# Attention start-up reordered (context item, cached-key transpose, value-product banks and waits), plus earlier down-weight load and activation-table warm-up

A Trainium2 kernel in raw Bass, reviewed for correctness before it was run.

## The reference

~~~python
import math
import jax, jax.numpy as jnp
from jax import lax
import numpy as np
D_MODEL = 1024
BATCH = 1
SEQ = 128
DEPTH = 1
DEC_BATCH = 1
DEC_SEQ = 512
PAST_LEN = 128
GRID_W = 64
N_HEADS = 8
QK_DIM = 64
V_DIM = 2 * QK_DIM
QK_COLS = N_HEADS * 2 * QK_DIM
V_COLS = N_HEADS * V_DIM
AXIS_DIM = QK_DIM // 2
ROPE_BASE = 10000.0
CONV_W = D_MODEL
CONV_K = 3
N_GROUPS = 4
EXPERTS_PER_GROUP = 4
N_EXPERTS = N_GROUPS * EXPERTS_PER_GROUP
TOP_K = 2
D_EXPERT = 512
Q_BLOCK = 128
IN_COLS = 3 * CONV_W + 2 * QK_COLS + V_COLS + 2 * D_MODEL
EPS = 1e-6
kernel_name = "hybrid_diffusion_conv_diffattn_hmoe_step"
def rms_norm(x, g):
    xf = x.astype(jnp.float32)
    xf = xf * lax.rsqrt(jnp.mean(xf * xf, axis=-1, keepdims=True) + EPS)
    return xf.astype(x.dtype) * g
def short_conv3(u, w):
    up = jnp.pad(u, ((0, 0), (1, 1), (0, 0)))
    return w[0] * up[:, :-2] + w[1] * up[:, 1:-1] + w[2] * up[:, 2:]
def axial_rope(x):
    n_tok = x.shape[1]
    rows = n_tok // GRID_W
    pos_row = jnp.repeat(jnp.arange(rows, dtype=jnp.float32), GRID_W)
    pos_col = jnp.tile(jnp.arange(GRID_W, dtype=jnp.float32), rows)
    inv_freq = 1.0 / (ROPE_BASE ** (jnp.arange(0, AXIS_DIM, 2, dtype=jnp.float32) / AXIS_DIM))
    half = AXIS_DIM // 2
    def rot(xa, pos):
        ang = pos[:, None] * inv_freq[None, :]
        cos = jnp.cos(ang)[None, :, None, None, :].astype(xa.dtype)
        sin = jnp.sin(ang)[None, :, None, None, :].astype(xa.dtype)
        x1, x2 = xa[..., :half], xa[..., half:]
        return jnp.concatenate([x1 * cos - x2 * sin, x1 * sin + x2 * cos], axis=-1)
    return jnp.concatenate([rot(x[..., :AXIS_DIM], pos_row), rot(x[..., AXIS_DIM:], pos_col)], axis=-1)
def diff_attention(q, k, v, lam):
    b, lq = q.shape[0], q.shape[1]
    nblk = lq // Q_BLOCK
    scale = 1.0 / math.sqrt(QK_DIM)
    qb = q.reshape(b, nblk, Q_BLOCK, N_HEADS, 2, QK_DIM).transpose(1, 0, 2, 3, 4, 5)
    def one_block(qblk):
        s = jnp.einsum('bqhcd,bkhcd->bchqk', qblk, k).astype(jnp.float32) * scale
        p = jax.nn.softmax(s, axis=-1)
        a = p[:, 0] - lam * p[:, 1]
        return jnp.einsum('bhqk,bkhv->bqhv', a.astype(v.dtype), v)
    o = lax.map(one_block, qb)
    return o.transpose(1, 0, 2, 3, 4).reshape(b, lq, N_HEADS, V_DIM)
def hier_moe(h, w_grp, b_grp, w_exp, b_exp, w1, w3, w2):
    shp = h.shape
    t = h.reshape(-1, shp[-1])
    g_logit = (t @ w_grp + b_grp).astype(jnp.float32)
    g_prob = jax.nn.softmax(g_logit, axis=-1)
    _, g_idx = lax.top_k(g_logit, 1)
    g_p = jnp.take_along_axis(g_prob, g_idx, axis=-1)
    e_logit = (t @ w_exp + b_exp).astype(jnp.float32).reshape(-1, N_GROUPS, EXPERTS_PER_GROUP)
    e_sel = jnp.take_along_axis(e_logit, g_idx[:, :, None], axis=1)[:, 0]
    top_v, top_i = lax.top_k(e_sel, TOP_K)
    w_top = jax.nn.softmax(top_v, axis=-1) * g_p
    expert_id = g_idx * EXPERTS_PER_GROUP + top_i
    combine = jnp.sum(jax.nn.one_hot(expert_id, N_EXPERTS, dtype=jnp.float32) * w_top[..., None], axis=1)
    combine = combine.astype(t.dtype)
    y = jnp.zeros_like(t)
    for e in range(N_EXPERTS):
        he = jax.nn.silu(t @ w1[e]) * (t @ w3[e])
        y = y + combine[:, e:e + 1] * (he @ w2[e])
    return y.reshape(shp)
def layer_forward(x, mod, is_latent, ctx_k, ctx_v, lam, lam_init,
                  norm1_g, w_in, conv_w, w_conv_out, q_norm_g, k_norm_g, subln_g,
                  w_attn_out, w_o, norm2_g, w_grp, b_grp, w_exp, b_exp, w1, w3, w2):
    b, l = x.shape[0], x.shape[1]
    shift1, scale1, gate1, shift2, scale2, gate2 = jnp.split(mod, 6, axis=-1)
    h = rms_norm(x, norm1_g) * (1 + scale1) + shift1
    z = h @ w_in
    sizes = [CONV_W, CONV_W, CONV_W, QK_COLS, QK_COLS, V_COLS, D_MODEL]
    idx = list(np.cumsum(sizes))
    cb, cc, cx, q, k, v, gc, ga = jnp.split(z, idx, axis=-1)
    y_conv = (cb * short_conv3(cc * cx, conv_w)) @ w_conv_out
    q = rms_norm(q.reshape(b, l, N_HEADS, 2, QK_DIM), q_norm_g)
    k = rms_norm(k.reshape(b, l, N_HEADS, 2, QK_DIM), k_norm_g)
    v = v.reshape(b, l, N_HEADS, V_DIM)
    if is_latent:
        q = axial_rope(q)
        k_lat = axial_rope(k)
        k_all = jnp.concatenate([k_lat, ctx_k], axis=1)
        v_all = jnp.concatenate([v, ctx_v], axis=1)
    else:
        k_all, v_all = k, v
    o = diff_attention(q, k_all, v_all, lam)
    o = rms_norm(o, subln_g) * (1.0 - lam_init)
    y_attn = o.reshape(b, l, V_COLS) @ w_attn_out
    mixed = jax.nn.sigmoid(gc) * y_conv + jax.nn.sigmoid(ga) * y_attn
    x = x + gate1 * (mixed @ w_o)
    h2 = rms_norm(x, norm2_g) * (1 + scale2) + shift2
    x = x + gate2 * hier_moe(h2, w_grp, b_grp, w_exp, b_exp, w1, w3, w2)
    return x, k, v
def setup_inputs(seed: int = 0) -> dict:
    key = jax.random.key(seed)
    ks = jax.random.split(key, 32)
    f32 = jnp.float32
    def nrm(k, shape, scale=1.0):
        return jax.random.normal(k, shape, f32) * scale
    d = D_MODEL
    return {
        "x_prompt": nrm(ks[0], (BATCH, SEQ, d)),
        "x_sample": nrm(ks[1], (DEC_BATCH, DEC_SEQ, d)),
        "cache_k": nrm(ks[2], (DEC_BATCH, DEPTH, PAST_LEN, N_HEADS, 2, QK_DIM)),
        "cache_v": nrm(ks[3], (DEC_BATCH, DEPTH, PAST_LEN, N_HEADS, V_DIM)),
        "c": nrm(ks[4], (DEC_BATCH, d)),
        "c_ctx": nrm(ks[5], (d,)),
        "w_ada": nrm(ks[6], (DEPTH, d, 6 * d), d ** -0.5),
        "b_ada": nrm(ks[7], (DEPTH, 6 * d), 0.02),
        "norm1_g": 1.0 + nrm(ks[8], (DEPTH, d), 0.02),
        "w_in": nrm(ks[9], (DEPTH, d, IN_COLS), d ** -0.5),
        "conv_w": nrm(ks[10], (DEPTH, CONV_K, CONV_W), CONV_K ** -0.5),
        "w_conv_out": nrm(ks[11], (DEPTH, CONV_W, d), CONV_W ** -0.5),
        "q_norm_g": 1.0 + nrm(ks[12], (DEPTH, QK_DIM), 0.02),
        "k_norm_g": 1.0 + nrm(ks[13], (DEPTH, QK_DIM), 0.02),
        "lambda_q1": nrm(ks[14], (DEPTH, QK_DIM), 0.1),
        "lambda_k1": nrm(ks[15], (DEPTH, QK_DIM), 0.1),
        "lambda_q2": nrm(ks[16], (DEPTH, QK_DIM), 0.1),
        "lambda_k2": nrm(ks[17], (DEPTH, QK_DIM), 0.1),
        "subln_g": 1.0 + nrm(ks[18], (DEPTH, V_DIM), 0.02),
        "w_attn_out": nrm(ks[19], (DEPTH, V_COLS, d), V_COLS ** -0.5),
        "w_o": nrm(ks[20], (DEPTH, d, d), d ** -0.5),
        "norm2_g": 1.0 + nrm(ks[21], (DEPTH, d), 0.02),
        "w_grp": nrm(ks[22], (DEPTH, d, N_GROUPS), d ** -0.5),
        "b_grp": nrm(ks[23], (DEPTH, N_GROUPS), 0.01),
        "w_exp": nrm(ks[24], (DEPTH, d, N_EXPERTS), d ** -0.5),
        "b_exp": nrm(ks[25], (DEPTH, N_EXPERTS), 0.01),
        "w1": nrm(ks[26], (DEPTH, N_EXPERTS, d, D_EXPERT), d ** -0.5),
        "w3": nrm(ks[27], (DEPTH, N_EXPERTS, d, D_EXPERT), d ** -0.5),
        "w2": nrm(ks[28], (DEPTH, N_EXPERTS, D_EXPERT, d), D_EXPERT ** -0.5),
    }
def reference(x_prompt, x_sample, cache_k, cache_v, c, c_ctx,
              w_ada, b_ada, norm1_g, w_in, conv_w, w_conv_out, q_norm_g, k_norm_g,
              lambda_q1, lambda_k1, lambda_q2, lambda_k2, subln_g, w_attn_out, w_o,
              norm2_g, w_grp, b_grp, w_exp, b_exp, w1, w3, w2):
    xp = x_prompt
    xs = x_sample
    new_k_list = []
    new_v_list = []
    for l in range(DEPTH):
        lam_init = 0.8 - 0.6 * math.exp(-0.3 * l)
        lam = (jnp.exp(jnp.sum((lambda_q1[l] * lambda_k1[l]).astype(jnp.float32)))
               - jnp.exp(jnp.sum((lambda_q2[l] * lambda_k2[l]).astype(jnp.float32)))
               + lam_init)
        mod_ctx = (jax.nn.silu(c_ctx) @ w_ada[l] + b_ada[l])[None, None, :]
        mod_lat = (jax.nn.silu(c) @ w_ada[l] + b_ada[l])[:, None, :]
        shared = (norm1_g[l], w_in[l], conv_w[l], w_conv_out[l], q_norm_g[l], k_norm_g[l],
                  subln_g[l], w_attn_out[l], w_o[l], norm2_g[l], w_grp[l], b_grp[l],
                  w_exp[l], b_exp[l], w1[l], w3[l], w2[l])
        xp, k_ctx, v_ctx = layer_forward(xp, mod_ctx, False, None, None, lam, lam_init, *shared)
        new_k_list.append(k_ctx)
        new_v_list.append(v_ctx)
        xs, _, _ = layer_forward(xs, mod_lat, True, cache_k[:, l], cache_v[:, l], lam, lam_init, *shared)
    new_k = jnp.stack(new_k_list, axis=1)
    new_v = jnp.stack(new_v_list, axis=1)
    return (xp, xs, new_k, new_v)
_drawn_inputs = setup_inputs
def setup_inputs(seed=0):
    import zlib
    import numpy as np
    out = dict(_drawn_inputs(seed))
    spreads = {}
    factors = {'q_norm_g': 6.288,
     'k_norm_g': 2.826,
     'lambda_q1': 8.0,
     'lambda_q2': 4.457,
     'lambda_k2': 3.253,
     'subln_g': 13.319,
     'b_grp': 15.51,
     'b_exp': 14.283,
     'cache_k': 8.0,
     'cache_v': 8.0,
     'norm2_g': 3.943}
    for name, (base, spread) in spreads.items():
        noise = np.random.default_rng([zlib.crc32(name.encode()), seed]).standard_normal(out[name].shape)
        drawn = base * np.exp(spread * noise) if base else spread * noise
        out[name] = __import__('jax').numpy.asarray(drawn.astype(out[name].dtype))
    for name, factor in factors.items():
        out[name] = (out[name] * factor).astype(out[name].dtype)
    return out
~~~

## The kernel before

This version passed the check below.

Parts that the change does not touch are left out, as marked.

~~~python
import math
from contextlib import ExitStack
import numpy as np
import concourse.bass as bass
from concourse import mybir
P = 128
D = 1024
N_LAT = 512
N_CTX = 128
T = N_LAT + N_CTX
NT = T // P
CTX = NT - 1
KT = D // P
HEADS = 8
QK = 64
GROUP_HEADS = 4
GROUPS = HEADS // GROUP_HEADS
GW = GROUP_HEADS * P
KEYS = T
KCOLS = KEYS + N_CTX
EXPERTS = 16
EGROUPS = 4
PER_GROUP = EXPERTS // EGROUPS
FF = 512
SLOTS = 128
SLOT_BITS = 7
CHUNKS = T // SLOTS
CH = 4096
PAIR_ROWS = 1024
PAIRS_ALL = 2 * PAIR_ROWS
W_SLOTS = 4
ACT_TILES = 3
LANE = 64
LAST_PAIR = 5
ADA_PAIRS = [(0, 2), (1, 3), (4, 5), (6, 7), (8, 9), (10, 11)]
EPS = 1e-6
LAM_INIT = 0.8 - 0.6 * math.exp(0.0)
SM_SCALE = 1.0 / math.sqrt(QK)
BIG = 1e30
COL = {}
for _name, _n in (("b_ada", 48), ("g1", 8), ("g2", 8), ("conv", 24), ("subln", 1), ("cT", 16), ("tokid", NT)):
    COL[_name] = (sum(n for _, n in COL.values()), _n)
COLS = sum(n for _, n in COL.values())
ROW = {}
for _name, _n in (("qg", 64), ("kg", 64), ("lam", 256), ("b_route", 20), ("desc", 4), ("ebase", 16)):
    ROW[_name] = (sum(n for _, n in ROW.values()), _n)
ROWS = sum(n for _, n in ROW.values())
TIME = (0, 3, 1, 4, 2)
PAIR_TILES = ((3, 1), (4, 2))
PAIR_OFFSET = (64, 192)
V_AT = (0, 1, 2, 3, 5)
Q, K, V_ROUND = range(3)
def round_start(g, r):
    return 2 * NT * g + NT * r
def is_plain(z):
    return z < NT or z % NT == 0
FEATURES = [("cc", 0), ("cx", 0), ("cb", 0), ("cc", 1), ("cx", 1), ("cb", 1), ("gc", 0), ("gc", 1), ("cv", 0), ("cv", 1), ("ga", 0), ("ga", 1),
            ("at", 0), ("at", 1)]
FCHUNK = {name: j for j, name in enumerate(FEATURES)}
FJOBS = 2 * len(FEATURES)
PRODUCTS = ("p1", "p6", "p7", "p5", "p2", "p3", "p4")
BANKS = 6
HALF = T // 2
def product_done(q, name):
    return len(PRODUCTS) * q + PRODUCTS.index(name) + 1
def chunk_done(j):
    return product_done(2 * j + 1, PRODUCTS[-1])
def product_bank(q, name):
    return (product_done(q, name) - 1) % BANKS
def oT_step(q, step):
    j = len(PRODUCTS) * (q - 2 * FCHUNK[("cc", 1)]) + step
    return j if 0 <= j < 2 * NT else None
CTX_AT = 8
ITEMS = GROUP_HEADS * (NT - 1) + 1
def item(n):
    m = n % ITEMS
    return None if m == CTX_AT else divmod(m - (m > CTX_AT), NT - 1)
def long_items(n):
    return n - n // ITEMS - (n % ITEMS > CTX_AT)
def psum_jobs():
    def xT(k):
        return ("xT", k, "dve" if k % 2 == 0 else "act")
    def T(z):
        return [("qkT", z, "act")]
    def products(m, a, *inside):
        jobs = []
        for name in PRODUCTS:
            jobs.append(("prod", (m, a, name), "act" if name == "p1" else "dve"))
            for after, more in inside:
                if after == name:
                    jobs += more
        return jobs
    jobs = [("ada", 0, "act"), xT(1), ("adaT", 0, "dve"), xT(0), xT(3), ("ada", 1, "act"), xT(2), ("adaT", 1, "dve")]
    jobs += [xT(k) for k in (5, 4, 7, 6)]
    for g in range(GROUPS):
        z = round_start(g, Q)
        if g == 0:
            for zz in range(NT):
                jobs.append(("qk", zz, "dve"))
                if zz:
                    jobs += T(zz - 1)
            jobs.append(("ada", 2, "act"))
        else:
            jobs += [("qk", z, "dve")] + products(3, 0, ("p3", T(z))) + products(3, 1, ("p2", T(z + 1)))
        z = round_start(g, K)
        jobs.append(("qk", z, "dve"))
        if g == 0:
            jobs += T(z - 1) + [("adaT", 2, "dve")] + products(1, 0, ("p3", T(z))) + [("ada", 3, "act")]
            jobs += products(1, 1, ("p7", [("adaT", 3, "dve")]), ("p2", T(z + 1)))
        else:
            jobs += T(z - 3) + products(4, 0, ("p1", T(z - 2)), ("p5", T(z - 1)), ("p3", T(z)))
            jobs += products(4, 1, ("p2", T(z + 1)))
        jobs += [("vA", g, "act")] + T(z + 2)
        if g == 0:
            jobs.append(("ada", 4, "act"))
        jobs += products(3 * g + 2, 0, ("p1", T(z + 3)), ("p7", [("adaT", 4, "dve")] if g == 0 else []), ("p5", T(z + 4)))
        jobs.append(("kcT", g, "act"))
    for j in range(2 * NT):
        if j:
            jobs.append(("x2T", j - 1, "act"))
        if j >= 4 and j % 2 == 0:
            jobs.append(("rank", (j - 4) // 2, "dve"))
        jobs.append(("wo", j, "dve"))
        if j >= 2 and j % 2 == 0:
            jobs.append(("route", (j - 2) // 2, "dve"))
    last = NT - 1
    jobs += [("rank", last - 1, "dve"), ("x2T", 2 * last + 1, "act"), ("route", last, "dve"), ("rank", last, "dve")]
    return jobs + [("count", 0, "dve")]
JOBS = psum_jobs()
INDEX = {(kind, n): j for j, (kind, n, _) in enumerate(JOBS)}
EMPTIED = []
_count = {"dve": 0, "act": 0}
for _, _, _who in JOBS:
    _count[_who] += 1
    EMPTIED.append((_who, _count[_who]))
def job_bank(j):
    if j < INDEX[("qk", 0)]:
        return 2 * (j % 4)
    if j < INDEX[("wo", 0)]:
        return (j - INDEX[("qk", 0)]) % 8
    return 2 * ((j - INDEX[("wo", 0)]) % 4)
def banks_of(j):
    return {job_bank(j), job_bank(j) + 1} if j < INDEX[("qk", 0)] else {job_bank(j)}
FREED_BY = [sorted({max(i for i in range(j) if bank in banks_of(i)) for bank in banks_of(j) if any(bank in banks_of(i) for i in range(j))})
            for j in range(len(JOBS))]
PAIRS = 4
ORDER = [PER_GROUP * (k % EGROUPS) + k // EGROUPS for k in range(EXPERTS)]
XG = 4
def build(nc, io):
    f32, i32, u32 = mybir.dt.float32, mybir.dt.int32, mybir.dt.uint32
    ALU, ACT, AX = mybir.AluOpType, mybir.ActivationFunctionType, mybir.AxisListType.X
    mult, add, sub = ALU.mult, ALU.add, ALU.subtract
    with ExitStack() as ctx:
        def sb(name, cols, dt=f32, rows=P):
            return ctx.enter_context(nc.sbuf_tensor(name, [rows, cols], dt))
        def sem(name):
            return ctx.enter_context(nc.semaphore(name))
# ... lines 158 to 163 left out
        ident = sb("ident", P)
        ones = sb("ones", P)
        tri = sb("tri", P)
        silu_c = sb("silu_c", 16)
# ... lines 168 to 187 left out
        idxc = sb("slot_now", 4, u32)
        unused = sb("unused", 3)
        smc = sb("context_softmax_stats", 32)
        comb = sb("pair_weights", 2 * NT)
# ... lines 192 to 194 left out
        psum = ctx.enter_context(nc.psum_tensor("psum", [P, 4096], f32))
        def psum_at(off):
            return psum[:, off:off + 512]
        Z = 10240
# ... lines 199 to 227 left out
        u2, u3 = at(Z + 16640, HALF), at(Z + 16960, HALF)
        p1, c22 = ropeC[:, 0:HALF], ropeS[:, 0:HALF]
        gate1 = at(Z + 10240, 2048).rearrange("p (v n) -> p v n", v=2)
        t_wo = at(Z + 16256, 512)
# ... lines 232 to 303 left out
        s_ws, s_kept = sem("qkv_weight_sums_made"), sem("tile_rows_kept")
        s_vprod, s_vp1, s_vread = sem("value_product_done"), sem("value_first_copied"), sem("value_product_read")
        s_lastTp, s_lastT = sem("last_probs_transposed"), sem("last_probsT_copied")
        s_aTp, s_aT, s_pv, s_o = sem("probs_transposed"), sem("probsT_copied"), sem("pv_done"), sem("o_copied")
# ... lines 308 to 331 left out
        s_acc, s_put = [sem(f"rows_gathered{b}") for b in range(2)], [sem(f"rows_put_back{b}") for b in range(2)]
        s_wgu = [sem(f"gate_up_loaded{b}") for b in range(2)]
        s_wd = [sem(f"down_loaded{b}") for b in range(2)]
        s_ofx, s_ofw, s_ofy, s_ofst = sem("more_tokens_gathered"), sem("more_weights_loaded"), sem("more_rows_put"), sem("more_rows_confirmed")
        s_outx = sem("x2_stored")
        block = ctx.enter_context(nc.Block())
        def emptied(eng, j):
            who, count = EMPTIED[j]
            eng.wait_ge(s_emptied[who], count)
        def job_done(eng, kind, n):
            eng.wait_ge(s_job, INDEX[(kind, n)] + 1)
        def job_psum(kind, n):
            bank = 512 * job_bank(INDEX[(kind, n)])
            return psum[:, bank:bank + 512 * len(banks_of(INDEX[(kind, n)]))]
        def product_psum(q, name):
            bank = 512 * product_bank(q, name)
            return psum[:, bank:bank + HALF]
        def v_psum(name):
            bank = 3072 + 512 * (PRODUCTS.index(name) % 2)
            return psum[:, bank:bank + 256]
        def tile_tokens(block_, i):
            if i == 0:
                return block_.rearrange("p k (s t) -> p k s t", s=2)[:, :, :, 0:64]
            lo = (None, 64, 192, 384, 512)[i]
            return block_[:, :, lo:lo + P]
        def kept_count(z):
            return 4 * (z // NT - 1) + z % NT
        def kept(tile):
            return v_sb[:, V_AT[tile], :]
        def more_chunks(eng, body):
            eng.wait_ge(s_meta, 1)
            total = eng.value_load(meta[0:1, 32:33], min_val=0, max_val=EXPERTS * CHUNKS)
            with eng.If(total > 0):
                with eng.Fori(0, EXPERTS) as e:
                    count = eng.value_load(meta[0:1, bass.ds(e, 1)], min_val=0, max_val=T)
                    base = eng.value_load(meta[0:1, bass.ds(e + 16, 1)], min_val=0, max_val=EXPERTS * CHUNKS)
                    with eng.Fori(1, CHUNKS) as c:
# ... lines 369 to 371 left out
        def _(sp):
# ... lines 373 to 407 left out
            load_pair(4)
            job_done(sp, "prod", (1, 1, "p4"))
            load_round(1, Q)
            sp.wait_ge(s_vprod, len(PRODUCTS))
            load_round(1, K)
            job_done(sp, "prod", (3, 1, "p4"))
            load_round(1, V_ROUND)
            def mod_row(dst, r):
                return sp.dma_start(dst, rows_dram[8 * r:8 * (r + 1), :].rearrange("a b -> (a b)").unsqueeze(0).to_broadcast([P, D]))
            def load_feature(j):
# ... lines 418 to 420 left out
                if j == 0:
                    job_done(sp, "prod", (4, 1, "p4"))
                elif j == 1:
                    sp.wait_ge(s_vprod, len(PRODUCTS) * GROUPS)
                else:
                    sp.wait_ge(s_fp, chunk_done(j - 2))
# ... lines 427 to 444 left out
                mod_row(gate1[:, v, :], v).then_inc(s_g1rows, 16)
            sp.wait_ge(s_fp, chunk_done(FCHUNK[("at", 1)]))
            for lane, n in enumerate(ADA_PAIRS[LAST_PAIR]):
                sp.dma_start(late_slot[lane], chunk_src(("ada", n))).then_inc(s_latew, 16)
            def load_gate_up(e, b):
                for j, w in enumerate((io["w1"], io["w3"])):
                    sp.dma_start(gu_slot[2 * b + j].rearrange("p (k n) -> p k n", k=KT), up_src(w, e)).then_inc(s_wgu[b], 16)
            def load_down(e, b):
                sp.dma_start(down[b].rearrange("p (k n) -> p k n", k=4), down_src(e)).then_inc(s_wd[b], 16)
            for i in range(NT - 1):
                sp.wait_ge(s_x2, 2 * i + 2)
                sp.dma_start(io["y_sample"][P * i:P * (i + 1), :], x_sb[:, D * i:D * (i + 1)]).then_inc(s_outx, 16)
                sp.wait_ge(s_h2, i + 1)
                sp.dma_start(h2_dram[P * i:P * (i + 1), :], h2[:, i, :]).then_inc(s_h2out, 16)
            job_done(sp, "wo", 2 * NT - 1)
            load_gate_up(ORDER[0], 0)
            sp.wait_ge(s_h2, NT)
            sp.dma_start(h2_dram[P * CTX:P * NT, :], h2[:, CTX, :]).then_inc(s_h2out, 16)
            sp.wait_ge(s_xg[0], 16)
            sp.dma_start(io["y_prompt"], x_sb[:, D * CTX:D * NT]).then_inc(s_outx, 16)
            sp.wait_ge(s_late, 1)
            load_gate_up(ORDER[1], 1)
            load_down(ORDER[0], 0)
            emptied(sp, INDEX[("wo", 2 * NT - 1)])
            load_down(ORDER[1], 1)
            sp.wait_ge(s_h2out, 16 * NT)
            for k in range(1, EXPERTS):
                if k + 1 < EXPERTS:
                    sp.wait_ge(s_gu, k)
                    load_gate_up(ORDER[k + 1], (k + 1) % 2)
                if 2 <= k:
                    sp.wait_ge(s_d, 2 * k - 2)
                    load_down(ORDER[k], k % 2)
            def more(e, c, k):
                sp.wait_ge(s_d, k * 2 + 2 * EXPERTS)
                for j, w in enumerate((io["w1"], io["w3"])):
                    sp.dma_start(gu_slot[j].rearrange("p (k n) -> p k n", k=KT), up_src(w, e)).then_inc(s_ofw, 16)
                sp.dma_start(down[0].rearrange("p (k n) -> p k n", k=4), down_src(e)).then_inc(s_ofw, 16)
            more_chunks(sp, more)
            job = sp.value_load(meta[0:1, 32:33], min_val=0, max_val=EXPERTS * CHUNKS)
            sp.wait_ge(s_outx, 16 * NT)
# ... lines 486 to 493 left out
        def _(pool):
            steps = [0]
            def link(ins):
                steps[0] += 1
                ins.then_inc(s_pool, 1)
                pool.wait_ge(s_pool, steps[0])
            nc.gpsimd.memset(ones[:, :], 1.0).then_inc(s_const, 1)
            link(nc.gpsimd.memset(ident[:, :], 0.0))
            nc.gpsimd.affine_select(out=ident[:, :], in_=ident[:, :], compare_op=ALU.not_equal, fill=1.0, base=0,
# ... lines 503 to 518 left out
            def rope(z):
# ... lines 520 to 523 left out
                if zz == 0:
                    if g == 0:
                        job_done(pool, "ada", 1)
                    else:
                        emptied(pool, INDEX[("kcT", g - 1)])
                        pool.wait_ge(s_pv, ITEMS * g)
                    pool.dma_start(kc, io["cache_k"][:, GW * g:GW * (g + 1)]).then_inc(s_kc[g], 16)
# ... lines 531 to 551 left out
            for g in range(GROUPS):
                for r in (Q, K):
                    m = 3 * g + r + 1
                    for part in range(NT):
                        rope(round_start(g, r) + part)
                        if part < 4:
                            if part == 0 and m == 4:
                                pool.wait_ge(s_vprod, len(PRODUCTS))
                            if part == 0 and m == 5:
                                job_done(pool, "prod", (3, 1, "p4"))
                            round_sum(m, part)
                if g == 0:
                    job_done(pool, "prod", (1, 1, "p4"))
                    for step in range(4):
                        round_sum(3, step)
            for j in range(len(FEATURES)):
                if j == 0:
                    job_done(pool, "prod", (4, 1, "p4"))
                elif j == 1:
                    pool.wait_ge(s_vprod, len(PRODUCTS) * GROUPS)
                    pool.wait_ge(s_fp, product_done(0, "p1"))
                else:
                    pool.wait_ge(s_fp, chunk_done(j - 2))
                pool.wait_ge(s_fw[j % 2], 16 * (j // 2 + 1))
                for step in range(4):
                    weight_sum(raw_slot[j % 2], sum_slot[j % 2], step, s_fs, 4 * j)
            def gather(b, index, signal):
                nc.gpsimd.indirect_dma_start(xg[b], None, h2_dram, bass.IndirectOffsetOnAxis(ap=index, axis=0)).then_inc(signal, 16)
            def take_rows(b, lat, ctx_, signal):
                nc.gpsimd.indirect_dma_start(acc_lat[b], None, io["y_sample"], bass.IndirectOffsetOnAxis(ap=lat, axis=0),
# ... lines 582 to 641 left out
        def _(act):
            A = nc.scalar.activation
# ... lines 644 to 657 left out
            act.wait_ge(s_cols, 16)
            A(silu_c[:, :], col("cT"), ACT.Silu).then_inc(s_silu, 1)
            act.wait_ge(s_silu, 1)
            act.wait_ge(s_lanes, 1)
# ... lines 662 to 703 left out
            def first_copy(m, a):
                if (m, a) == (3, 0):
                    act.wait_ge(s_vread, 6)
                elif (m, a) != (1, 0):
                    emptied(act, INDEX[("prod", (m, 0, "p4") if a else (m - 1, 1, "p4"))])
                evict("prod", (m, a, "p1"), first_p, job_psum("prod", (m, a, "p1"))[:, 0:256])
            for g in range(GROUPS):
# ... lines 711 to 752 left out
                qkT_copy(z + 4)
                evict("kcT", g, kT[:, :, N_LAT:KEYS], job_psum("kcT", g)[:, 0:GW].rearrange("p (h t) -> p h t", h=GROUP_HEADS))
                def probs_T(n):
                    act.wait_ge(s_aTp, n + 1)
# ... lines 757 to 762 left out
                def exps(n, fifth):
# ... lines 764 to 766 left out
                    S = psum[:, 1536 * (n % 2):1536 * (n % 2 + 1)]
# ... lines 768 to 784 left out
                exps(start, False)
                emptied(act, INDEX[("prod", (3 * g + 2, 0, "p4"))])
                act.wait_ge(s_vprod, len(PRODUCTS) * g + 1)
                A(first_p, v_psum("p1"), ACT.Copy).then_inc(s_vp1, 1)
                exps(start + 1, False)
                exps(start + 2, False)
                act.wait_ge(s_vread, 6 * g + 5)
                act.dma_start(io["new_v"][:, GW * g:GW * (g + 1)], v_sb[:, 5, :]).then_inc(s_nv, 16)
                for m in range(2, ITEMS + 2):
# ... lines 794 to 814 left out
            def feature_job(q):
                kind, c = FEATURES[q // 2]
                n0 = 4 * c + q % 2
                act.wait_ge(s_fp, product_done(q, "p1"))
                if q:
                    act.wait_ge(s_fuse, q)
                A(p1, product_psum(q, "p1"), ACT.Copy).then_inc(s_fc, 1)
                oT_copies(q, range(0, 7))
                if kind in ("gc", "ga"):
# ... lines 824 to 847 left out
            A(g_exp, g_less, ACT.Exp)
            A(e_exp, e_less, ACT.Exp).then_inc(s_rexp, 1)
            def tokens_T(k):
                act.wait_ge(s_T, k + 1)
                A(xgT.rearrange("p k s -> p (k s)"), psum[:, 0:1024], ACT.Copy).then_inc(s_xgT, 1)
            def gate(k):
                act.wait_ge(s_gu, k + 1)
                A(sg, psum[:, 1024:1536], ACT.Silu).then_inc(s_sg, 1)
            def hidden_T(k):
                act.wait_ge(s_HT, k + 1)
                A(hhT.rearrange("p k s -> p (k s)"), psum[:, 2048:2560], ACT.Copy).then_inc(s_hhT, 1)
            act.wait_ge(s_late, 1)
            A(late_rows, late_psum, ACT.Copy).then_inc(s_late_rows, 1)
            tokens_T(0)
            act.wait_ge(s_late_packT, 1)
            A(late_rowsT, late_rows_psum[0:16, 0:P], ACT.Copy).then_inc(s_late_copied, 1)
            act.wait_ge(s_late_copied, 1)
            act.dma_start(rows_dram[48:64, :], late_rowsT).then_inc(s_late_out, 16)
            act.wait_ge(s_late_out, 16)
            for v in range(2):
                act.dma_start(gate2[:, v, :], rows_dram[48 + 8 * v:56 + 8 * v, :].rearrange("a b -> (a b)").unsqueeze(0)
                              .to_broadcast([P, D])).then_inc(s_g2rows, 16)
            gate(0)
            tokens_T(1)
            hidden_T(0)
            with act.Fori(1, EXPERTS - 1) as e:
                gate(e)
                tokens_T(e + 1)
                hidden_T(e)
            gate(EXPERTS - 1)
            hidden_T(EXPERTS - 1)
            def more(e, c, k):
                tokens_T(k + EXPERTS)
                gate(k + EXPERTS)
                hidden_T(k + EXPERTS)
            more_chunks(act, more)
        @block.vector
        def _(dve):
            V = nc.vector
# ... lines 887 to 903 left out
            def ada_copy(p):
                job_done(dve, "adaT", p)
                made = job_psum("adaT", p)[:, 0:512].rearrange("p (t l v) -> p l t v", t=4, v=2)
                for lane, n in enumerate(ADA_PAIRS[p]):
                    last = V.tensor_tensor(mod[:, 8 * n:8 * n + 8].rearrange("p (n v) -> p n v", v=2), made[:, LANE // 2 * lane],
                                           col("b_ada")[:, 4 * n:4 * n + 4].unsqueeze(2).to_broadcast([P, 4, 2]), add)
                last.then_inc(s_emptied["dve"], 1)
            def first_scale(p):
                ada_copy(p)
                emptied(dve, INDEX[("adaT", p)])
                V.scalar_tensor_tensor(out=a1[:, 8 * p:8 * p + 8].rearrange("p (k v) -> p k v", v=2),
                                       in0=mod[:, 16 + 8 * p:24 + 8 * p].rearrange("p (k v) -> p k v", v=2), scalar=1.0,
# ... lines 916 to 936 left out
            C = ropet[:, 0:256].rearrange("p (i d) -> p i d", i=4)
            S = ropet[:, 256:512].rearrange("p (i x a f) -> p i x a f", i=4, x=2, a=2)
# ... lines 939 to 951 left out
            def qk_norm(z):
# ... lines 953 to 966 left out
                if is_plain(z):
                    ins.then_inc(s_emptied["dve"], 1)
                    emptied(dve, INDEX[("qk", z)])
                else:
                    link(ins)
# ... lines 972 to 984 left out
            def read_product(m, a, name, out, value):
                job_done(dve, "prod", (m, a, name))
                V.tensor_tensor(out, job_psum("prod", (m, a, name))[:, 0:256], value, add).then_inc(s_emptied["dve"], 1)
                emptied(dve, INDEX[("prod", (m, a, name))])
            def products_start(m, a):
# ... lines 990 to 1006 left out
            def value_read(g, name, out, value, last=True):
                dve.wait_ge(s_vprod, len(PRODUCTS) * g + PRODUCTS.index(name) + 1)
                ins = V.tensor_tensor(out, v_psum(name), value, add)
                if last:
                    ins.then_inc(s_vread, 1)
                    dve.wait_ge(s_vread, 6 * g + ("p6", "p7", "p5", "p2", "p3", "p4").index(name) + 1)
            for g in range(GROUPS):
                z = round_start(g, Q)
# ... lines 1015 to 1153 left out
            def feature_job(q, between):
# ... lines 1155 to 1169 left out
                dve.wait_ge(s_fc, q + 1)
                read("p6", u2, p1).then_inc(s_fev, 1)
                between(0)
                dve.wait_ge(s_fev, 6 * q + 1)
                read("p7", u3, u2).then_inc(s_fev, 1)
                between(1)
                dve.wait_ge(s_fev, 6 * q + 2)
                read("p5", block(n1, HALF, T, c22), u3)
                read("p5", u2, u2).then_inc(s_fev, 1)
                dve.wait_ge(s_fev, 6 * q + 3)
                if factor is not None:
# ... lines 1181 to 1184 left out
                if factor is not None:
                    times(n0, 0, 0, HALF, p1).then_inc(s_fuse, 1)
                else:
                    dve.sem_inc(s_fuse, 1)
                read("p3", block(n0, HALF, T, u2), u2).then_inc(s_fev, 1)
                dve.wait_ge(s_fev, 6 * q + 5)
                if factor is not None:
                    ins = times(n0, 0, HALF, T, u2)
                if kind == "at":
                    link(ins)
                    V.tensor_tensor(mixT[:, n0, :], mixT[:, n0, :], merged[:, n0, :], add)
                    V.tensor_tensor(mixT[:, n1, HALF:T], mixT[:, n1, HALF:T], merged[:, n1, HALF:T], add)
                read("p4", block(n1, 0, HALF, u3), u3).then_inc(s_fev, 1)
                dve.wait_ge(s_fev, 6 * q + 6)
                if factor is not None:
# ... lines 1200 to 1435 left out
        def _(pe):
# ... lines 1437 to 1452 left out
            def ada_T(p):
                ps = open_job("adaT", p)
                emptied(pe, INDEX[("ada", p)])
                for t in range(4):
                    last = tr(ps[:, P * t:P * (t + 1)], ada_rows[p % 2][:, P * t:P * (t + 1)], ident[:, :])
# ... lines 1458 to 1482 left out
            def tok_job(kind, n, m, i):
                ps = open_job(kind, n)
                pe.wait_ge(s_raw[m % 2], 16 * (m // 2 + 1))
                for k in range(KT):
                    if (kind, n) == ("qk", 0):
                        emptied(pe, INDEX[("xT", k)])
                    w = raw_slot[m % 2][:, k, :]
                    if i == 0:
# ... lines 1491 to 1496 left out
            def product_mm(ps, m, a, name):
# ... lines 1498 to 1502 left out
                def token_sum(s):
                    return th[:, s, :, off:off + P]
                x_, w_ = {"p1": (tokens(0, 0), block(0, 0)), "p6": (token_sum(1), made[:, 1]), "p7": (token_sum(2), made[:, 2]),
                          "p5": (token_sum(0), made[:, 0]), "p2": (tokens(1, 0), block(0, 1)), "p3": (tokens(1, 1), made[:, 3]),
                          "p4": (token_sum(3), block(1, 1))}[name]
                for k in range(4):
                    last = mm(ps[:, 0:256], x_[:, k, :], w_[:, k, :], start=(k == 0), stop=(k == 3))
                return last
            def product(m, a, *names):
                pe.wait_ge(s_th, 4)
                pe.wait_ge(s_ws, 4 * m)
                for name in names:
                    product_mm(open_job("prod", (m, a, name)), m, a, name).then_inc(s_job, 1)
            def qk_T(z):
                ps = open_job("qkT", z)
# ... lines 1518 to 1521 left out
            for g in range(GROUPS):
# ... lines 1523 to 1529 left out
                else:
                    tok_job("qk", z, 3, 0)
                    product(3, 0, "p1", "p6", "p7", "p5", "p2", "p3")
                    qk_T(z)
                    product(3, 0, "p4")
                    product(3, 1, "p1", "p6", "p7", "p5", "p2")
                    qk_T(z + 1)
                    product(3, 1, "p3", "p4")
                z = round_start(g, K)
                m = 3 * g + 1
                tok_job("qk", z, m, 0)
                if g == 0:
                    qk_T(z - 1)
                    ada_T(2)
                    product(m, 0, "p1", "p6", "p7", "p5", "p2", "p3")
                else:
                    qk_T(z - 3)
                    product(m, 0, "p1")
                    qk_T(z - 2)
                    product(m, 0, "p6", "p7", "p5")
                    qk_T(z - 1)
                    product(m, 0, "p2", "p3")
                qk_T(z)
                product(m, 0, "p4")
                if g == 0:
                    ada(3)
                product(m, 1, "p1", "p6", "p7")
                if g == 0:
                    ada_T(3)
                product(m, 1, "p5", "p2")
                qk_T(z + 1)
                product(m, 1, "p3", "p4")
                tok_job("vA", g, m + 1, 0)
                qk_T(z + 2)
                if g == 0:
                    ada(4)
                product(m + 1, 0, "p1")
                qk_T(z + 3)
                product(m + 1, 0, "p6", "p7")
                if g == 0:
                    ada_T(4)
                product(m + 1, 0, "p5")
                qk_T(z + 4)
                product(m + 1, 0, "p2", "p3", "p4")
                ps = open_job("kcT", g)
                pe.wait_ge(s_kc[g], 16)
                for h in range(GROUP_HEADS):
                    last = tr(ps[:, P * h:P * (h + 1)], kc[:, P * h:P * (h + 1)], ident[:, :])
                last.then_inc(s_job, 1)
                for n in range(8):
                    emptied(pe, INDEX[("kcT", g)] - n)
                def scores(n):
                    if n >= 2:
                        pe.wait_ge(s_exp, n - 1)
                    base = 1536 * (n % 2)
                    if item(n) is None:
                        for h in range(GROUP_HEADS):
                            for c in range(2):
                                half = slice(64 * c, 64 * (c + 1))
                                lo = base + GW * c + P * h
                                last = mm(psum[:, lo:lo + P], qT[half, h, P * CTX:P * NT], kT[half, h, KEYS:KEYS + N_CTX], start=True, stop=True)
                        last.then_inc(s_scores, 1)
                        return
                    h, i = item(n)
                    parts = ((0, 512, 640, 512), (1, 384, 640, 384), (0, 0, 512, 0), (1, 0, 384, 0))
                    for j, (c, lo, hi, key) in enumerate(parts):
                        if j == 3:
                            pe.wait_ge(s_tail, long_items(n + 1))
                        q = qT[64 * c:64 * (c + 1), h, P * i:P * (i + 1)]
                        last = mm(psum[:, base + KEYS * c + lo:base + KEYS * c + hi], q,
                                  kT[64 * c:64 * (c + 1), h, key:key + hi - lo], start=True, stop=True)
                        if j == 0:
                            last.then_inc(s_tail, 1)
                    last.then_inc(s_scores, 1)
                def value_product(name):
                    order = PRODUCTS.index(name)
                    if order == 2:
                        pe.wait_ge(s_vp1, g + 1)
                    elif order > 2:
                        pe.wait_ge(s_vread, 6 * g + order - 2)
                    product_mm(v_psum(name), 3 * g + 2, 1, name).then_inc(s_vprod, 1)
                start = ITEMS * g
                scores(start)
                scores(start + 1)
                value_product("p1")
                value_product("p6")
                value_product("p7")
                scores(start + 2)
                value_product("p5")
                value_product("p2")
                value_product("p3")
                value_product("p4")
                pe.wait_ge(s_vread, 6 * g + 6)
                pe.wait_ge(s_vc[g], 16)
                for m in range(ITEMS):
                    n = start + m
                    pe.wait_ge(s_mix, n + 1)
                    for j in range(4):
                        last = tr(psum[:, 3072 + P * j:3072 + P * (j + 1)], amix[n % 2][:, P * j:P * (j + 1)], ident[:, :])
                    last.then_inc(s_aTp, 1)
                    if m + 3 < ITEMS:
                        scores(n + 3)
                    pe.wait_ge(s_aT, n + 1)
                    if item(n) is not None:
                        tr(psum[:, 3072:3200], amix[n % 2][:, P * 4:P * 5], ident[:, :]).then_inc(s_lastTp, 1)
                    if m >= 1:
                        pe.wait_ge(s_o, n)
                    if item(n) is None:
                        for h in range(GROUP_HEADS):
                            last = mm(psum[:, 3584 + P * h:3712 + P * h], aT[n % 2][:, P * h:P * (h + 1)], v_sb[:, 5, P * h:P * (h + 1)],
                                      start=True, stop=True)
                    else:
                        h = item(n)[0]
                        for j in range(NT):
                            if j == 4:
                                pe.wait_ge(s_lastT, long_items(n + 1))
                            last = mm(psum[:, 3840:3968], aT[n % 2][:, P * j:P * (j + 1)], v_sb[:, j, P * h:P * (h + 1)],
                                      start=(j == 0), stop=(j == NT - 1))
                    last.then_inc(s_pv, 1)
                if g == 0:
                    pe.wait_ge(s_o, ITEMS)
            pe.wait_ge(s_rowpack, 1)
            tr(psum[0:48, 3072:3200], rowpack[:, 0:48], ident[:, :]).then_inc(s_rowsTp, 1)
            def feature_product(q, name, w, src):
                g = product_done(q, name) - 1
                if g >= BANKS:
                    q_old, order = divmod(g - BANKS, len(PRODUCTS))
                    if order == 0:
                        pe.wait_ge(s_fc, q_old + 1)
# ... lines 1659 to 1663 left out
            def feature_job(q):
# ... lines 1665 to 1684 left out
                def between(step):
                    n = oT_step(q, step)
                    if n is not None:
# ... lines 1688 to 1697 left out
                        last.then_inc(s_oTp, 1)
                operands = {"p1": (block(0, 0), tokens(0, 0)), "p6": (weight_sum(1), sums_[:, 1]), "p7": (weight_sum(2), sums_[:, 2]),
                            "p5": (weight_sum(0), sums_[:, 0]), "p2": (block(0, 1), tokens(1, 0)), "p3": (weight_sum(3), tokens(1, 1)),
                            "p4": (block(1, 1), sums_[:, 3])}
                for step, name in enumerate(PRODUCTS):
                    feature_product(q, name, *operands[name])
                    between(step)
            for q in range(FJOBS):
                feature_job(q)
                if q == 2 * FCHUNK[("at", 0)] + 1:
                    pe.wait_ge(s_rpart, 1)
                    mm(psum[:, 3072:3112], ones[:, :], r_part, start=True, stop=True).then_inc(s_rbias, 1)
            last_job = FJOBS - 1
            pe.wait_ge(s_fev, 6 * last_job + 4)
# ... lines 1712 to 1727 left out
            def route_part(i, ps, half):
                emptied(pe, INDEX[("x2T", 2 * i + half)])
                for k in range(4 * half, 4 * half + 4):
                    last = mm(ps[:, 0:20], x2T[:, i, k, :], rw_fold[:, int(i == CTX), k, :], start=(k == 0), stop=(k == KT - 1))
# ... lines 1732 to 1736 left out
            def rank(i):
# ... lines 1738 to 1740 left out
                if i:
                    last = mm(ps[:, 0:16], ones[:, :], rt[i - 1][:, 48:64], start=False, stop=True)
                last.then_inc(s_job, 1)
            def table(i):
# ... lines 1745 to 1775 left out
            pe.wait_ge(s_rexp_in, 1)
            mm(ps[:, 0:16], ones[:, :], rt[NT - 1][:, 48:64], start=True, stop=True).then_inc(s_job, 1)
            ada_part(LAST_PAIR, late_psum, range(6, 8), late_slot).then_inc(s_late, 1)
            emptied(pe, INDEX[("count", 0)])
# ... lines 1780 to 1864 left out
def kernel(**inputs):
# ... lines 1866 to 1886 left out
    io = {name: nc.dram_tensor("in_" + name, a.shape, f32, kind="ExternalInput").ap() for name, a in arrays.items()}
    outs = {"y_prompt": (N_CTX, D), "y_sample": (N_LAT, D), "new_k": (P, D), "new_v": (P, D)}
    for name, shape in outs.items():
        io[name] = nc.dram_tensor(name, shape, f32, kind="ExternalOutput").ap()
    for name, shape, dt in (("rows_scratch", (64, P), f32), ("h2_scratch", (T, D), f32), ("y_scratch", (PAIRS_ALL, D), f32),
                            ("table_scratch", (SLOTS, EXPERTS * CHUNKS), u32)):
        io[name] = nc.dram_tensor(name, shape, dt, kind="Internal").ap()
# ... lines 1894 to 1898 left out
~~~

## The change

The change shortens the hand-over from the projection products to attention, and the start of the expert phase. The context item becomes the first of each group's 17 items. The cached-key transpose moves ahead of the last two products, and the single wait on all eight PSUM banks becomes per-bank waits, so scores can start while the last products are still being read. The value products swap banks, so the first probability transpose needs only five of the six value reads. The first down-projection weights are loaded earlier, and a dummy Silu brings in its activation table during a DMA wait.

~~~diff
--- before.py
+++ after.py
@@ -69,9 +69,9 @@
     return (product_done(q, name) - 1) % BANKS
 def oT_step(q, step):
     j = len(PRODUCTS) * (q - 2 * FCHUNK[("cc", 1)]) + step
     return j if 0 <= j < 2 * NT else None
-CTX_AT = 8
+CTX_AT = 0
 ITEMS = GROUP_HEADS * (NT - 1) + 1
 def item(n):
     m = n % ITEMS
     return None if m == CTX_AT else divmod(m - (m > CTX_AT), NT - 1)
@@ -112,10 +112,10 @@
             jobs += products(4, 1, ("p2", T(z + 1)))
         jobs += [("vA", g, "act")] + T(z + 2)
         if g == 0:
             jobs.append(("ada", 4, "act"))
-        jobs += products(3 * g + 2, 0, ("p1", T(z + 3)), ("p7", [("adaT", 4, "dve")] if g == 0 else []), ("p5", T(z + 4)))
-        jobs.append(("kcT", g, "act"))
+        jobs += products(3 * g + 2, 0, ("p1", T(z + 3)), ("p7", [("adaT", 4, "dve")] if g == 0 else []), ("p5", T(z + 4)),
+                         ("p2", [("kcT", g, "act")]))
     for j in range(2 * NT):
         if j:
             jobs.append(("x2T", j - 1, "act"))
         if j >= 4 and j % 2 == 0:
@@ -346,9 +346,9 @@
         def product_psum(q, name):
             bank = 512 * product_bank(q, name)
             return psum[:, bank:bank + HALF]
         def v_psum(name):
-            bank = 3072 + 512 * (PRODUCTS.index(name) % 2)
+            bank = 3072 + 512 * ((PRODUCTS.index(name) + 1) % 2)
             return psum[:, bank:bank + 256]
         def tile_tokens(block_, i):
             if i == 0:
                 return block_.rearrange("p k (s t) -> p k s t", s=2)[:, :, :, 0:64]
@@ -459,13 +459,13 @@
             job_done(sp, "wo", 2 * NT - 1)
             load_gate_up(ORDER[0], 0)
             sp.wait_ge(s_h2, NT)
             sp.dma_start(h2_dram[P * CTX:P * NT, :], h2[:, CTX, :]).then_inc(s_h2out, 16)
+            load_down(ORDER[0], 0)
             sp.wait_ge(s_xg[0], 16)
             sp.dma_start(io["y_prompt"], x_sb[:, D * CTX:D * NT]).then_inc(s_outx, 16)
             sp.wait_ge(s_late, 1)
             load_gate_up(ORDER[1], 1)
-            load_down(ORDER[0], 0)
             emptied(sp, INDEX[("wo", 2 * NT - 1)])
             load_down(ORDER[1], 1)
             sp.wait_ge(s_h2out, 16 * NT)
             for k in range(1, EXPERTS):
@@ -862,8 +862,9 @@
             act.wait_ge(s_late_packT, 1)
             A(late_rowsT, late_rows_psum[0:16, 0:P], ACT.Copy).then_inc(s_late_copied, 1)
             act.wait_ge(s_late_copied, 1)
             act.dma_start(rows_dram[48:64, :], late_rowsT).then_inc(s_late_out, 16)
+            A(unused[:, 2:3], ones[:, 0:1], ACT.Silu)
             act.wait_ge(s_late_out, 16)
             for v in range(2):
                 act.dma_start(gate2[:, v, :], rows_dram[48 + 8 * v:56 + 8 * v, :].rearrange("a b -> (a b)").unsqueeze(0)
                               .to_broadcast([P, D])).then_inc(s_g2rows, 16)
@@ -1569,16 +1570,20 @@
                 if g == 0:
                     ada_T(4)
                 product(m + 1, 0, "p5")
                 qk_T(z + 4)
-                product(m + 1, 0, "p2", "p3", "p4")
+                product(m + 1, 0, "p2")
                 ps = open_job("kcT", g)
                 pe.wait_ge(s_kc[g], 16)
                 for h in range(GROUP_HEADS):
                     last = tr(ps[:, P * h:P * (h + 1)], kc[:, P * h:P * (h + 1)], ident[:, :])
                 last.then_inc(s_job, 1)
-                for n in range(8):
-                    emptied(pe, INDEX[("kcT", g)] - n)
+                product(m + 1, 0, "p3", "p4")
+                def bank_emptied(*banks):
+                    final = INDEX[("prod", (m + 1, 0, "p4"))]
+                    for j in range(final - 7, final + 1):
+                        if job_bank(j) in banks:
+                            emptied(pe, j)
                 def scores(n):
                     if n >= 2:
                         pe.wait_ge(s_exp, n - 1)
                     base = 1536 * (n % 2)
@@ -1608,19 +1613,23 @@
                     elif order > 2:
                         pe.wait_ge(s_vread, 6 * g + order - 2)
                     product_mm(v_psum(name), 3 * g + 2, 1, name).then_inc(s_vprod, 1)
                 start = ITEMS * g
+                emptied(pe, INDEX[("kcT", g)])
+                bank_emptied(*range(3 * (start % 2), 3 * (start % 2) + 3))
                 scores(start)
+                bank_emptied(*range(3 - 3 * (start % 2), 6 - 3 * (start % 2)))
                 scores(start + 1)
+                bank_emptied(6, 7)
                 value_product("p1")
                 value_product("p6")
                 value_product("p7")
                 scores(start + 2)
                 value_product("p5")
                 value_product("p2")
                 value_product("p3")
                 value_product("p4")
-                pe.wait_ge(s_vread, 6 * g + 6)
+                pe.wait_ge(s_vread, 6 * g + 5)
                 pe.wait_ge(s_vc[g], 16)
                 for m in range(ITEMS):
                     n = start + m
                     pe.wait_ge(s_mix, n + 1)
@@ -1633,8 +1642,10 @@
                     if item(n) is not None:
                         tr(psum[:, 3072:3200], amix[n % 2][:, P * 4:P * 5], ident[:, :]).then_inc(s_lastTp, 1)
                     if m >= 1:
                         pe.wait_ge(s_o, n)
+                    else:
+                        pe.wait_ge(s_vread, 6 * g + 6)
                     if item(n) is None:
                         for h in range(GROUP_HEADS):
                             last = mm(psum[:, 3584 + P * h:3712 + P * h], aT[n % 2][:, P * h:P * (h + 1)], v_sb[:, 5, P * h:P * (h + 1)],
                                       start=True, stop=True)
~~~

## The check

The check is the build for the chip, then a run in the instruction-level simulator with its race detector on. The run must end, and the outputs must be finite and agree with the reference within bounds. The ways it can end:

A. it passes
B. a data race: two accesses to the same memory (SBUF, PSUM or DRAM) that nothing orders, a PSUM bank conflict among them
C. a semaphore race: a wait that different increments can meet, or an increment or clear that is not ordered with a wait and can change what the wait sees
D. deadlock or hang: instructions wait on each other for ever, whether the build finds the cycle, the simulator stops, or the run times out
E. NaN or inf turns up in an output or on the way
F. wrong values: finite, but they differ from the reference by more than the check allows
G. a read of memory that was never written or still holds another tile's data, or an access out of bounds
H. the build refuses the kernel: no space, an operand or instruction that the hardware rules do not allow, or a check of the builder such as low-precision accumulation
I. the chip stops the program with an error

## The review, before the run

**Job order.** `JOBS` now emits p5, qkT(z+4), p2, kcT, p3, p4. TensorE issues the same sequence: `product(m + 1, 0, "p2")`, the kcT job, then `product(m + 1, 0, "p3", "p4")`. ScalarE empties only p1, the qkT jobs and kcT here, in unchanged order. VectorE empties the same products in the same order. The `s_job` and `s_emptied` counts therefore still agree.

**PSUM banks at attention start.** Counting from `("qk", 0)`, the last eight jobs of group 0 have indices 37–44:
- Banks 0, 1 and 2 hold qkT, p2 and kcT.
- Banks 3, 4 and 5 hold p3, p4 and p7.
- Banks 6 and 7 hold adaT and p5.

`scores(0)` writes within banks 0–2 and `scores(1)` writes banks 3–5, each after its own `bank_emptied`.

In group 1 the indices are 86–93, with kcT, p3 and p4 in banks 3–5. `start = 17` is odd, so `scores(17)` has base 1536 and waits for exactly those banks. Eight consecutive jobs cover every bank. `bank_emptied` closes over `m`, but every call precedes `for m in range(ITEMS)`.

**Operands of early scores.** `emptied(pe, INDEX[("kcT", g)])` is a ScalarE count, so every earlier qT and kT copy is also finished. Scores may now precede the last VectorE reads, but TensorE writes only PSUM. The cache scale makes a row maximum necessary. That maximum presumably comes from VectorE after its p4 read, which would also order ScalarE's exponentials.

**Value banks.** p1, p7, p2 and p4 now use bank 7; p6, p5 and p3 use bank 6.
- p7 waits for `s_vp1`; p5 waits for read 1 (p6); p2 for read 2 (p7); p3 for read 3 (p5); p4 for read 4 (p2). Each is the previous occupant of its bank.
- The first transpose writes bank 6, last used by p3, which is read 5. The wait `6 * g + 5` fits.
- The first PV writes bank 7, last used by p4. The new `else` waits for `6 * g + 6`.
- Context values in `v_sb[:, 5, :]` and the long items' values that the value products give are complete by that sixth read; the cached values have their own `s_vc` wait.

This respects the bank rule in the Trainium skill's "PSUM — Partial Sum Buffer": two engines may not touch the same bank and quadrant at once.

**Context item first.** `item(0)` and `item(17)` are None. `item(1)` is (0, 0) and `item(16)` is (3, 3). `long_items` gives 0, 1, 16, 16, 17 for n = 1, 2, 17, 18, 19, which are correct prefix counts for `s_tail` and `s_lastT`. Context parity is unchanged: the old places 8 and 25 had parities 0 and 1, as 0 and 17 do. The ScalarE and VectorE item loops are largely unseen, but they already had to handle a context item.

**Progress.** Value products depend on `s_vp1` and `s_vread`. `s_vp1` follows `exps(start)`, whose scores are issued first. No new wait points back at work that TensorE issues later.

**Silu warm-up.** It runs after `s_late_copied` has been waited for, so an earlier ScalarE write to `unused` is complete. `ones` is constant and already initialised. Nothing shown reads `unused`.

**Down weights.** This is the place that deserves the least trust. `load_down(ORDER[0], 0)` used to follow `sp.wait_ge(s_late, 1)`. It now follows only the last wo matmul and `s_h2 >= NT`. `s_late` comes after every route, rank and count matmul, so a slot sharing memory with `x2T` would now race. The layout of `down[0]` is not shown.

Slots holding mixT or rows consumed while making h2 would be free at the new place. The separate `emptied` wait still guards `down[1]`. `late_slot` is more naturally the other gate/up pair, whose load stays behind `s_late`. The `s_wd[0]` count does not change.

**Numerics and shapes.** The arithmetic, tile shapes and dtypes are the same. Only order and bank addresses move.

The visible waits close every PSUM suspicion. The remaining doubt is the aliasing of `down[0]` and the unseen item loops.

Chances: A 0.69, B 0.16, C 0.02, D 0.04, E 0.01, F 0.04, G 0.02, H 0.01, I 0.01.

Forecast: A

## The result

The version passed the check.

## An earlier try

An earlier version of this change failed with a data race:

~~~text
PsumBankConflict: PSUM bank conflict (core 0): DVE READ(psum) and the earlier PE WRITE(psum) both use PSUM bank 4, partitions 0-31, and nothing orders them: the earlier instruction is PE instruction #854 and engine DVE is only synchronized with PE instructions through #844. Two engines may not access one 2048-byte PSUM bank within the same 32-partition quadrant at the same time, reads included and whether or not their bytes overlap (here partitions 0-127 on PE and 0-127 on DVE): the bank is one single-ported RAM per partition and the hardware does not arbitrate. On trn2 the NEFF runs to completion and NRT reports TRAINIUM_NC_ERROR_TYPE_PSUM_COLLISION (NRT_EXEC_COMPLETED_WITH_ERR, code 1004), a colliding read can return corrupted data and a colliding Activation or DVE write is mostly dropped; measured for every pairing of a PE write, an Activation read or write and a DVE read or write in one block, clean across quadrants and across banks. Order the two with a semaphore wait, or put them on different banks. (neuron-cc's scheduler fences such pairs, in a pass concourse does not run; Tile serializes the accesses to each PSUM bank.)
[cut]
~~~

From that version to this one:

~~~diff
--- before.py
+++ after.py
@@ -1609,21 +1609,21 @@
                 def value_product(name):
                     order = PRODUCTS.index(name)
                     if order == 2:
                         pe.wait_ge(s_vp1, g + 1)
                     elif order > 2:
                         pe.wait_ge(s_vread, 6 * g + order - 2)
                     product_mm(v_psum(name), 3 * g + 2, 1, name).then_inc(s_vprod, 1)
                 start = ITEMS * g
                 emptied(pe, INDEX[("kcT", g)])
-                bank_emptied(0, 1, 2)
+                bank_emptied(*range(3 * (start % 2), 3 * (start % 2) + 3))
                 scores(start)
-                bank_emptied(3, 4, 5)
+                bank_emptied(*range(3 - 3 * (start % 2), 6 - 3 * (start % 2)))
                 scores(start + 1)
                 bank_emptied(6, 7)
                 value_product("p1")
                 value_product("p6")
                 value_product("p7")
                 scores(start + 2)
                 value_product("p5")
                 value_product("p2")
                 value_product("p3")
~~~

## Which parts matter

Each of these was run through the same check:

- the change without its part at lines 73 to 73 (from `CTX_AT = 8`) of the kernel before: passed the check
- the change without its part at lines 116 to 350 (from `jobs += products(3 * g + 2, 0, ("p1", T(z + 3)), ("p7", [("adaT", 4, "`) of the kernel before: failed with a data race ("PsumBankConflict: PSUM bank conflict (core 0): DVE READ(psum) and the earlier PE WRITE(psum) both use PSUM bank 2, partitions 0-31, and nothing orders them: the earlier instruction is PE instruction #341 and engine DVE is only synchronized with PE instructions through #340. Two engines may not access one 2048-byte PSUM bank within the same 32-partition quadrant at the same time, reads included and whether or not their bytes overlap (here partitions 0-127 on PE and 0-127 on DVE): the bank is one single-ported RAM per partition and the hardware does not ar")
- the change without its part at lines 1622 to 1637 (from `pe.wait_ge(s_vread, 6 * g + 6)`) of the kernel before: passed the check

## Why

**Which banks the first scores of a group overwrite.** This is the riskiest place, and the earlier try failed here. PSUM jobs rotate over eight banks from `("qk", 0)`.

- In group 0, kcT, p3 and p4 are jobs 42, 43 and 44, in banks 2, 3 and 4.
- In group 1 they are jobs 91, 92 and 93, in banks 3, 4 and 5.

Scores use `base = 1536 * (n % 2)`. With `ITEMS` 17, `start` is 0 for group 0 and 17 for group 1. The first scores therefore fall within banks 0–2 in group 0, but within banks 3–5 in group 1.

The earlier try always called `bank_emptied(0, 1, 2)` before `scores(start)`. In group 1 that reaches only as far as p2 (job 90) among the VectorE jobs. `scores(17)`, a context item, writes banks 3 and 4 while VectorE may still be reading p3 in bank 4. The tool message names bank 4, a DVE read and a PE write. Of the first two score items of group 0, only `scores(1)` writes bank 4, and it did wait for it, so the failing place is group 1.

The passing version derives the banks from the parity with `bank_emptied(*range(3 * (start % 2), 3 * (start % 2) + 3))`. In group 1 this waits for p3 and p4. Because p4 is the last of these jobs, that wait is as strong as the old one over eight jobs. Only in group 0 can the first scores run ahead of the p3 and p4 reads.

**Agreement of the job list with TensorE's order.** `s_job` is one running count, and `job_done` waits for `INDEX[(kind, n)] + 1`. `JOBS` and TensorE must therefore issue kcT at the same place, and both now put it after p2.

Leaving out lines 116 to 350 failed on bank 2. The tool reported VectorE synchronized through PE instruction #340, with the conflicting write at #341. With the old list p3 is job 42, bank 2, and kcT is job 44, while TensorE still issues kcT before p3. The kcT increment then satisfies VectorE's wait for p3, and VectorE reads bank 2 as TensorE begins writing it. The bank number and the adjacent instruction numbers fit this account.

**Value-product banks and the shortened wait.** With `(PRODUCTS.index(name) + 1) % 2`, p6, p5 and p3 use bank 6, and p1, p7, p2 and p4 use bank 7. The first probability transpose writes bank 6, whose last reader is p3's, read 5; `pe.wait_ge(s_vread, 6 * g + 5)` covers it. The first PV writes bank 7, last read for p4, and the new `else` waits for `6 * g + 6`.

With the old banks, p4 would sit in bank 6 and a wait of five would be too short. The run that restored the old banks also restored the old job list and stopped at bank 2, so it does not test this point. The run without lines 1622 to 1637 kept the stronger wait of six and passed, as expected.

**Context item first.** The run that kept `CTX_AT = 8` also passed. The counts adapt through `item` and `long_items`, which with `CTX_AT = 0` gives 0, 1, 16, 16, 17 at n = 1, 2, 17, 18, 19.

**The earlier load into `down[0]`.** It now precedes `sp.wait_ge(s_late, 1)`. The full run raised no race, so what remains orders it. The layout is left out, so which wait does so is not settled. Removing this part or the extra Silu alone was not run.

## On a chip

No chip run is shown, so whether the reordering saves time is open. The page "ScalarE: Activation LUTs" of the Trainium skill says that the back end places a table load before each activation that needs one, which supports the purpose of the extra Silu but does not show that its load falls inside the DMA wait.

## The review in hindsight

The forecast was right. The deciding step was the bank count for both groups, in particular "`start = 17` is odd, so `scores(17)` has base 1536 and waits for exactly those banks". The earlier try failed in exactly that place, where the waits had been fixed to the bank order of group 0. The check that `JOBS` and TensorE agree was also borne out: the run with the old list failed.

The review gave the least trust to `down[0]`, where no run shows a fault. It did not remark that in group 1 the first bank wait already covers every job, so the relaxation of the bank wait only acts in group 0. Neither affects the verdict.

## What to carry to other kernels

When one wait over all PSUM banks is split into waits per bank, work out the bank numbers for every trip of the outer loop. An odd item count flips the double-buffer parity, and waits written for the first group then guard the wrong banks in the second. When a running counter identifies jobs by position, move a job in the table and in the issuing engine together, and check that the order in each emptying engine still matches its counts; otherwise another job's increment can meet the wait. Two engines on one bank and quadrant at the same time conflict even at different bytes, as "PSUM — Partial Sum Buffer" in the Trainium skill states, so check banks rather than columns.
